# A change to a kernel

A Trainium2 kernel in raw Bass. Each change is traced through the code before it is run; then its result is given, and at the end why.

## The inputs

From the reference program:

~~~python
D_MODEL = 2048
BATCH = 1
SEQ = 256
DEPTH = 1
DEC_BATCH = 8
DEC_SEQ = 8
PAST_LEN = 256
PAGE_SIZE = 128
GLA_HEADS = 4
GLA_DK = 128
GLA_DV = 256
GLA_KW = GLA_HEADS * GLA_DK
GLA_VW = GLA_HEADS * GLA_DV
GLA_RANK = 16
GLA_TAU = 16.0
GLA_CHUNK = 64
FOX_HEADS = 8
FOX_DH = 128
FOX_W = FOX_HEADS * FOX_DH
FOX_BLOCK = 128
D_FF = ((8 * D_MODEL + 3 * 256 - 1) // (3 * 256)) * 256
EPS = 1e-6
IN_SPLITS = (GLA_KW, GLA_KW, GLA_VW, GLA_VW, GLA_RANK, FOX_W, FOX_W, FOX_W, FOX_HEADS, D_MODEL, D_MODEL)
D_IN = 2 * GLA_KW + 2 * GLA_VW + GLA_RANK + 3 * FOX_W + FOX_HEADS + 2 * D_MODEL
kernel_name = 'gla_fox_parallel_hybrid_step'
_drawn_inputs = setup_inputs
def setup_inputs(seed: int = 0) -> dict:
    key = jax.random.key(seed)
    ks = jax.random.split(key, 24)
    f32 = jnp.float32
    n_pages = PAST_LEN // PAGE_SIZE
    n_pool = (DEC_BATCH * n_pages * 5) // 4
    nrm = lambda k, shape, scale: jax.random.normal(k, shape, f32) * scale
    gain = lambda k, shape: 1.0 + 0.02 * jax.random.normal(k, shape, f32)
    page_table = jax.random.permutation(ks[6], n_pool)[: DEC_BATCH * n_pages].reshape(DEC_BATCH, n_pages).astype(jnp.int32)
    return {
        'x_prompt': nrm(ks[0], (BATCH, SEQ, D_MODEL), 1.0),
        'x_sample': nrm(ks[1], (DEC_BATCH, DEC_SEQ, D_MODEL), 1.0),
        'cache_k': nrm(ks[2], (DEPTH, n_pool, PAGE_SIZE, FOX_HEADS, FOX_DH), 1.0),
        'cache_v': nrm(ks[3], (DEPTH, n_pool, PAGE_SIZE, FOX_HEADS, FOX_DH), 1.0),
        'cache_lf': jax.nn.log_sigmoid(2.0 + jax.random.normal(ks[4], (DEPTH, n_pool, PAGE_SIZE, FOX_HEADS), f32)),
        'state_gla': nrm(ks[5], (DEPTH, DEC_BATCH, GLA_HEADS, GLA_DK, GLA_DV), 0.5),
        'page_table': page_table,
        'g_attn': gain(ks[7], (DEPTH, D_MODEL)),
        'w_in': nrm(ks[8], (DEPTH, D_MODEL, D_IN), D_MODEL ** -0.5),
        'w_gla_a2': nrm(ks[9], (DEPTH, GLA_RANK, GLA_KW), GLA_RANK ** -0.5),
        'b_gla_a': nrm(ks[10], (DEPTH, GLA_KW), 0.1),
        'b_fox_f': 2.0 + nrm(ks[11], (DEPTH, FOX_HEADS), 0.1),
        'g_gla_norm': gain(ks[12], (DEPTH, GLA_VW)),
        'w_pa': nrm(ks[13], (DEPTH, GLA_VW, D_MODEL), GLA_VW ** -0.5),
        'w_pb': nrm(ks[14], (DEPTH, FOX_W, D_MODEL), FOX_W ** -0.5),
        'w_o': nrm(ks[15], (DEPTH, D_MODEL, D_MODEL), D_MODEL ** -0.5),
        'g_ffn': gain(ks[16], (DEPTH, D_MODEL)),
        'w_gate': nrm(ks[17], (DEPTH, D_MODEL, D_FF), D_MODEL ** -0.5),
        'w_up': nrm(ks[18], (DEPTH, D_MODEL, D_FF), D_MODEL ** -0.5),
        'w_down': nrm(ks[19], (DEPTH, D_FF, D_MODEL), D_FF ** -0.5),
        'g_final': gain(ks[20], (D_MODEL,)),
    }
def setup_inputs(seed=0):
    import zlib
    import numpy as np
    out = dict(_drawn_inputs(seed))
    spreads = {}
    factors = {'g_gla_norm': 8.0, 'g_ffn': 4.158, 'g_final': 8.266, 'cache_lf': 3.441}
    for name, (base, spread) in spreads.items():
        noise = np.random.default_rng([zlib.crc32(name.encode()), seed]).standard_normal(out[name].shape)
        drawn = base * np.exp(spread * noise) if base else spread * noise
        out[name] = __import__('jax').numpy.asarray(drawn.astype(out[name].dtype))
    for name, factor in factors.items():
        out[name] = (out[name] * factor).astype(out[name].dtype)
    return out
~~~

## The kernel

This version passes the check below. Parts that the changes do not touch are left out, as marked.

~~~python
from contextlib import ExitStack
from itertools import product
import numpy as np
import concourse.bass as bass
from concourse import mybir
F32 = mybir.dt.float32
F32R = mybir.dt.float32r
I32 = mybir.dt.int32
I8 = mybir.dt.int8
ALU = mybir.AluOpType
ACT = mybir.ActivationFunctionType
AX = mybir.AxisListType.X
ds = bass.ds
P = 128
EPS = 1e-6
NEVER = -3.0e38
SLOTS = 4
LEAD = 2
UNIT = 8
D, SEQ, NB, NT = 2048, 256, 8, 8
SAMPLE = NB * NT
T = SEQ + SAMPLE
TT = T + SAMPLE
GH, DK, DV = 4, 128, 256
FH, DH = 8, 128
PAGE, PAGES, POOL = 128, 2, 20
RANK = 16
KT = D // P
VT = DV // P
# ... lines 30 to 37 left out
GR = GV + GH * DV
GA1 = GR + GH * DV
FQ = GA1 + RANK
FK = FQ + FH * DH
FV = FK + FH * DH
FF = FV + FH * DH
GATE_A = FF + FH
GATE_B = GATE_A + D
# ... lines 46 to 58 stand in the diff
J_CHUNK = 2 * CT + KT
V0, V1, Q, K, R0, R1, FOX, GATES = 0, 1, 2, 3, 4, 5, 6, 12
G_ATTN, G_FFN, G_FINAL, G_GLA, B_GLA, B_FOX = 0, KT, 2 * KT, 3 * KT, 3 * KT + GH * VT, 3 * KT + GH * VT + GH
FOX_AT = (21, 27)
# ... lines 63 to 69 stand in the diff
def bank_of(job):
    return FIRST_BANK.get(job, job % 2)
SIGNALS = """
half_landed_0 half_landed_1 half_landed_2 half_landed_3 half_landed_4 half_landed_5 half_landed_6 half_landed_7 weights_landed_0 weights_landed_1 weights_landed_2 weights_landed_3 pages_landed gains_landed a2_landed lf_past_landed
# ... lines 74 to 80 stand in the diff
gla_states_ready gla_states_s_ready gla_o_done gla_inter_done r_ready swish_exp_ready gla_squares
gla_mean_ready gla_rstd_rough gla_o_scaled gla_turned_back gla_out_ready gla_high_ready gla_low_ready gla_k_own_ready attn_zeroed own_rows_ready
# ... lines 83 to 96 left out
def hybrid_step(nc, xT, cache_kT, cache_v, cache_lf, state_gla, page_table, gains_in, w_gla_a2, w_narrow, w_project,
                w_merge, w_out, w_gate_up, w_down_a, w_down_b, yT, state_prompt, state_sample, kT, vT, lfT):
    with ExitStack() as ctx:
        def sb(name, shape, dt=F32):
            return ctx.enter_context(nc.sbuf_tensor(name, shape, dt))
# ... lines 102 to 108 left out
        gates = sb("gates", [P, 2 * KT, T])
# ... lines 110 to 117 left out
        def part(at, *shape, rows=P, start=0):
            n = 1
            for s in shape:
                n *= s
            v = area[start:start + rows, at:at + n]
            if len(shape) == 2:
                v = v.rearrange("p (a b) -> p a b", a=shape[0])
            return v
        x_raw = gates[:, 0:KT, :]
# ... lines 127 to 152 left out
        v_tok = part(4096, 4, DH)
        probs = part(4608, 3 * P)
        probs_t = part(4992, 3, P)
        probs_s = part(5376, 2, 2 * P + 32)
        o_s = part(4608, 2, DH)
        own_st = part(5632, 2, P, rows=32)
        probs_st = part(5888, 2 * PAGES, P)
# ... lines 160 to 165 left out
        scan_fox = spare[0:FH, 0:T]
        lf_past = spare[:, 320:448].rearrange("p (g n) -> p g n", g=PAGES)
# ... lines 168 to 173 stand in the diff
        ga1_parts = b_low[0:80, KT - 4, :]
        idle = b_low[:, 0:2, :].rearrange("p a b -> p (a b)")[:, 0:512]
        square = part(0, T)
        sum_sq = part(320, T)
        rstd = part(640, T)
        rtmp = part(960, T)
        mean = part(1280, T)
        gate_s = part(1600, T)
        silu_g = part(1920, T)
        up_s = part(2240, T)
        hidden = part(2560, T)
        ident = sb("ident", [P, P])
# ... lines 186 to 194 left out
        gains = sb("gains", [P, 61])
# ... lines 196 to 200 left out
        psum = ctx.enter_context(nc.psum_tensor("banks", [P, 8, 512], F32))
        def bank(b, a=0, n=512, rows=P):
            return psum[0:rows, b, a:a + n]
        def bank3(b, a, m, n, rows=P):
# ... lines 205 to 213 left out
        on = {name: ctx.enter_context(nc.semaphore(name)) for name in SIGNALS}
        landed = [on[f"weights_landed_{s}"] for s in range(SLOTS)]
# ... lines 216 to 218 left out
        def _(sp):
            def load(u, source):
                if u >= 2 * SLOTS:
                    sp.wait_ge(on["low_ready"], u - 2 * SLOTS + 1)
# ... lines 223 to 229 stand in the diff
                sp.dma_start(raw[:, u, cols], first_units[u][:, cols]).then_inc(half_landed[n], 16)
            load_half(0)
            for c in range(8):
# ... lines 233 to 238 stand in the diff
                for s in range(TURN_UNITS):
                    u = U_PROJECT + TURN_UNITS * i + s
                    if u > SLOTS:
                        load(u, w_project[u - U_PROJECT])
                    if i == 0 and 4 <= s < 12:
                        if s == 4:
                            sp.wait_ge(on["pages_landed"], 16)
                        for n in range(2 * (s - 4), 2 * (s - 4) + 2):
                            page.append(ds(sp.value_load(pages[0:1, n:n + 1], min_val=0, max_val=POOL - 1), 1))
                    if i == 0 and s == 12:
                        sp.wait_ge(on["x_squared"], KT // 2)
                        sp.wait_ge(on["x_low_ready"], KT)
                    if i == 0 and 12 <= s < 16:
                        for n in range(4 * (s - 12), 4 * (s - 12) + 4):
                            sp.dma_start(lf_past[:, n % PAGES, FH * (n // PAGES):FH * (n // PAGES) + FH], cache_lf[page[n], :, :].rearrange("o k h -> (o k) h")
                                         ).then_inc(on["lf_past_landed"], 16)
                    if s == 5:
                        sp.wait_ge(on["fox_pv_done"], 2 * i)
                        sp.dma_start(states_s, state_gla[:, i, :, :].rearrange("b k v -> k b v")
                                     ).then_inc(on["states_landed"], 16)
                    for j, at in enumerate((22, 27)):
                        if at <= s < at + 2:
                            if s == at and j == 0:
                                sp.wait_ge(on["gla_inter_done"], i + 1)
                                sp.wait_ge(on["gla_squares"], 4 * (i + 1))
                                sp.wait_ge(on["state_prompt_stored"], 16 * (i + 1))
                            if s == at and j == 1:
                                sp.wait_ge(on["fox_qk_done"], 2 * i + 1)
                            for n in range(8 * (s - at), 8 * (s - at) + 8):
                                sp.dma_start(keys[:, n, :], cache_kT[page[n], 2 * i + j, :, :].rearrange("o d k -> (o d) k")
                                             ).then_inc(on["keys_landed"], 16)
                    for j, (at, pieces) in enumerate(((25, 4), (32, 2))):
                        if at <= s < at + pieces:
                            if s == at and j == 0:
                                sp.wait_ge(on["state_sample_stored"], 16 * (i + 1))
                            if s == at and j == 1:
                                sp.wait_ge(on["fox_spv_done"], 2 * i + 1)
# ... lines 276 to 279 left out
            for s in range(2 * KT):
                load(U_MERGE + s, w_merge[s])
                if s == 27:
                    sp.wait_ge(on["merged_ready"], 4)
                    sp.dma_start(gates[:, 4:8, :], xT[:, 0:4, :]).then_inc(on["x_back_0"], 16)
                if s == 31:
                    sp.wait_ge(on["merged_ready"], 8)
                    sp.dma_start(gates[:, 12:16, :], xT[:, 4:8, :]).then_inc(on["x_back_1"], 16)
            for s in range(2 * KT):
                load(U_OUT + s, w_out[s])
                if s == 3:
                    sp.wait_ge(on["merged_ready"], 12)
                    sp.dma_start(gates[:, 20:24, :], xT[:, 8:12, :]).then_inc(on["x_back_2"], 16)
                if s == 7:
                    sp.wait_ge(on["merged_ready"], 16)
                    sp.dma_start(gates[:, 28:32, :], xT[:, 12:16, :]).then_inc(on["x_back_3"], 16)
# ... lines 296 to 301 left out
            for g in range(0, len(Y_PIECES), 2):
                m, n = Y_PIECES[g]
                sp.wait_ge(on[f"y_ready_{g}"], 1)
                sp.dma_start(yT[:, m:m + n, :], gates[:, tile_b(m):tile_b(m) + n, :]).then_inc(on["y_stored"], 16)
            sp.wait_ge(on["y_stored"], 16 * len(Y_PIECES))
        @block.gpsimd
        def _(pool):
            steps = [0]
            def link(instruction):
                steps[0] += 1
                instruction.then_inc(on["pool_steps"], 1)
                pool.wait_ge(on["pool_steps"], steps[0])
            pool.memset(idle.bitcast(F32), 1.0).then_inc(on["idle_ready"], 1)
            pool.memset(ones[:, :], 1.0).then_inc(on["ones_ready"], 1)
            link(pool.memset(ident[:, :], 0.0))
# ... lines 317 to 322 stand in the diff
            link(pool.affine_select(out=keep_p[0:CH, :], in_=keep_p[0:CH, :], compare_op=ALU.is_ge,
                                    fill=0.0, base=0, pattern=[[1, CH]], channel_multiplier=-1))
            for rows, at in ((P, CH + 32), (CH, 0)):
                keep = keep_s[0:rows, :]
# ... lines 327 to 336 left out
            link(pool.affine_select(out=causal[:, :], in_=causal[:, :], compare_op=ALU.is_ge, fill=NEVER,
                                    base=0, pattern=[[-1, P]], channel_multiplier=1))
            pool.wait_ge(on["x_low_ready"], KT)
            pool.wait_ge(on["x_squared"], KT // 2)
            pool.memset(w_a2, 0.0).then_inc(on["a2_zeroed"], 1)
            link(pool.memset(scan_gla, 1.0))
            link(pool.memset(scan_gla[:, 0:SEQ].rearrange("p (c t) -> p c t", t=CH)[:, :, 0:1], 0.0))
            pool.memset(scan_gla[:, SEQ:T].rearrange("p (c t) -> p c t", t=NT)[:, :, 0:1], 0.0
# ... lines 345 to 352 left out
            link(pool.affine_select(out=minus_head, in_=minus_head, compare_op=ALU.not_equal,
                                    fill=-1.0, base=-64, pattern=[[0, NB], [-1, FH]], channel_multiplier=1))
# ... lines 355 to 361 left out
            pool.sem_inc(on["constants_ready"], 1)
# ... lines 363 to 365 left out
            for head in range(FH):
                if head:
                    pool.wait_ge(on["fox_qk_done"], head)
                for at in (0, SAMPLE):
                    rows = slice(at, at + SAMPLE)
                    of_batches = ident[rows, rows].rearrange("p (a j h) -> p a j h", a=2, h=FH)[:, :, :, head:head + 1]
                    link(pool.tensor_copy(batch_rows[rows, :, :].rearrange("p a (j x) -> p a j x", j=4),
                                          of_batches.to_broadcast([SAMPLE, 2, 4, 32])))
                pool.sem_inc(on["batch_rows_ready"], 1)
# ... lines 375 to 380 left out
        def _(act):
            steps = [0]
            def link(instruction):
                steps[0] += 1
# ... lines 385 to 391 stand in the diff
                n = tiles_of(u) * P
                act.activation(high[:, u % SLOTS, 0:n], raw[:, u % SLOTS, 0:n], ACT.Copy).then_inc(on["high_ready"], 1)
# ... lines 394 to 397 left out
            def square_x(c):
                act.activation(squares_x[:, c, :], x_raw[:, 2 * c:2 * c + 2, :].rearrange("p a b -> p (a b)"), ACT.Square
                               ).then_inc(on["x_squared"], 1)
            def first_turn(s):
# ... lines 402 to 404 left out
                if s == 3:
                    act.wait_ge(on["a2_zeroed"], 1)
                    for r in range(3):
                        act.dma_start(w_a2[32 * r:32 * r + RANK, :], w_gla_a2[:, :]).then_inc(on["a2_landed"], 16)
# ... lines 409 to 460 left out
            def fox(i, j, step):
                head = 2 * i + j
                if step == -4:
                    act.wait_ge(on["jobs_read"], J_PROJECT + JOBS * i + FOX + 3 * j + 2)
                    act.dma_start(kT[head], fox_qkv[:, j, 1, :]).then_inc(on[f"kv_stored_{j}"], 16)
                if step == -2:
                    act.wait_ge(on["jobs_read"], J_PROJECT + JOBS * i + FOX + 3 * j + 3)
# ... lines 468 to 496 left out
            def sigmoid(g, half, read):
                act.wait_ge(on["jobs_read"], read)
# ... lines 499 to 508 left out
            def y_feature(m):
                act.wait_ge(on["resid_final"], m + 1)
                act.activation(square, gates[:, tile_a(m), :], ACT.Square).then_inc(on["y_square_ready"], 1)
                act.activation(gates[:, tile_b(m), :], gates[:, tile_a(m), :], ACT.Copy,
                               scale=gains[:, G_FINAL + m:G_FINAL + m + 1]).then_inc(on["y_feat_ready"], 1)
            act.preload_act_table_set("natural_log_exp_and_others")
            act.dma_start(gains[:, :], gains_in[:, :]).then_inc(on["gains_landed"], 16)
            act.dma_start(pages[:, :], page_table.rearrange("b g -> (b g)").rearrange("(o n) -> o n", o=1)
                          ).then_inc(on["pages_landed"], 16)
            def prepare_half(n):
                u, half = FIRST_HALVES[n]
                cols = slice(4 * P * half, 4 * P * half + 4 * P)
                act.wait_ge(half_landed[n], 16)
                act.activation(high[:, u, cols], raw[:, u, cols], ACT.Copy).then_inc(on["half_high_ready"], 1)
            prepare_half(0)
            act.wait_ge(on["gains_landed"], 16)
            for c in range(8):
                act.wait_ge(on[f"x_landed_{c}"], 16)
                for k in (2 * c, 2 * c + 1):
                    act.activation(a_high[:, k, :], x_raw[:, k, :], ACT.Copy, scale=gains[:, G_ATTN + k:G_ATTN + k + 1]
                                   ).then_inc(on["x_high_ready"], 1)
                if c < 7:
# ... lines 531 to 537 stand in the diff
                    for j, at in enumerate(FOX_AT):
                        fox(i, j, s - at)
            for s in range(2 * KT):
                prepare(U_MERGE + s + LEAD)
                if s < 4:
                    sigmoid(s, 0, J_PROJECT + TURNS * JOBS - 4)
                elif s < 8:
                    sigmoid(s - 4, 1, J_PROJECT + TURNS * JOBS)
                if s >= KT + 2:
                    merged_high(s - KT - 2)
            for s in range(2 * KT):
                prepare(U_OUT + s + LEAD)
# ... lines 550 to 578 left out
            act.activation(rstd, bank(2, 0, T), ACT.Ln, scale=1.0 / D, bias=eps[:, :]).then_inc(on["y_sum_read"], 1)
# ... lines 580 to 586 left out
        def _(dve):
            steps = [0]
            def link(instruction):
                steps[0] += 1
# ... lines 591 to 597 stand in the diff
                dve.tensor_tensor(low[:, u % SLOTS, 0:n], raw[:, u % SLOTS, 0:n], high[:, u % SLOTS, 0:n].bitcast(F32),
                                  ALU.subtract).then_inc(on["low_ready"], 1)
# ... lines 600 to 603 left out
                link(dve.tensor_tensor(y, y, t, ALU.mult))
# ... lines 605 to 611 stand in the diff
                    last = dve.tensor_tensor(v_f[:, k - V0, 0:T], out, rstd_x[:, :], ALU.mult)
                elif k == Q:
                    last = dve.scalar_tensor_tensor(out=q_dec, in0=out, scalar=DK ** -0.5, in1=q_dec if i else rstd_x[:, :],
                                                    op0=ALU.mult, op1=ALU.mult)
                elif k == K:
# ... lines 617 to 619 left out
                elif k in (R0, R1):
                    link(dve.tensor_tensor(silu_r[:, k - R0, :], out, rstd_x[:, :], ALU.mult))
                    dve.sem_inc(on["r_ready"], 1)
                    dve.sem_inc(on["jobs_read"], 1)
# ... lines 624 to 635 left out
                last.then_inc(on["jobs_read"], 1)
            def mean_of_x():
                dve.wait_ge(on["x_sum_spread"], 1)
                link(dve.tensor_scalar(mean_x, bank(7, 0, T), 1.0 / D, EPS, ALU.mult, ALU.add))
                dve.sem_inc(on["x_mean_ready"], 1)
            def first_turn(s):
# ... lines 642 to 647 left out
                                      ).then_inc(on["x_summed"], 1)
# ... lines 649 to 658 stand in the diff
                                      ).then_inc(on["z_all_ready"], 1)
# ... lines 660 to 664 left out
                if s == 9:
                    link(dve.tensor_tensor(z_row, psum[96:96 + FH, 6, 0:T], rstd_x[96:96 + FH, :], ALU.mult))
                    link(dve.tensor_scalar(z_row, z_row, gains[0:FH, B_FOX:B_FOX + 1], None, ALU.add))
                    dve.sem_inc(on["z_row_ready"], 1)
                if s == 10:
                    dve.wait_ge(on["a2_high_ready"], 1)
                    dve.wait_ge(on["ga1_high_ready"], 1)
                    dve.tensor_tensor(ga1_parts[32:32 + RANK, :], ga1[32:32 + RANK, :], ga1_parts[32:32 + RANK, :].bitcast(F32), ALU.subtract
# ... lines 673 to 675 left out
                if s == 12:
                    dve.wait_ge(on["e_row_ready"], 1)
                    link(dve.scalar_tensor_tensor(out=lf_rows, in0=z_row, scalar=0.0, in1=e_row, op0=ALU.min, op1=ALU.subtract))
                    dve.sem_inc(on["lf_rows_ready"], 1)
# ... lines 680 to 683 left out
                if s == 19:
                    dve.wait_ge(on["ident_ready"], 1)
# ... lines 686 to 699 left out
                    dve.tensor_copy(c_tok[:, :, :], bank3(2, 0, 4, FH)).then_inc(on["c_tok_read"], 1)
                if s in (23, 24, 25):
# ... lines 702 to 705 left out
                    if h == 3:
                        dve.wait_ge(on["a2_read"], 3)
                        dve.sem_inc(on["z_all_ready"], 1)
# ... lines 709 to 728 left out
            def gla(i, s):
                if s == (7 if i == 0 else 0):
# ... lines 731 to 737 left out
                    dve.sem_inc(on["to_end_ready"], 1)
                if s == (5 if i else 7):
# ... lines 740 to 742 left out
                    else:
                        dve.wait_ge(on["jobs_read"], J_PROJECT + Q + 1)
# ... lines 745 to 762 left out
                if s == 13:
# ... lines 764 to 769 left out
                    dve.sem_inc(on["gla_states_ready"], 1)
# ... lines 771 to 776 left out
                if s == 17:
                    dve.wait_ge(on["gla_squares"], 4 * i + 4)
                    link(dve.tensor_scalar(norm[:, 0, :], norm[:, 0, :], 1.0 / DV, EPS, ALU.mult, ALU.add))
                    dve.sem_inc(on["gla_mean_ready"], 1)
# ... lines 781 to 789 left out
                if s == 20:
# ... lines 791 to 798 left out
                    dve.sem_inc(on["gla_out_ready"], 1)
# ... lines 800 to 851 left out
            def gate_a_read(m):
                dve.wait_ge(on["sig_ready"], m // 4 + 1)
                dve.wait_ge(on["units_multiplied"], U_MERGE + m + 1)
                a = gates[:, tile_a(m), :]
                dve.tensor_tensor(a, bank((J_MERGE + m) % 2, 0, T), a, ALU.mult).then_inc(on["jobs_read"], 1)
            def gate_b_read(m):
                dve.wait_ge(on["sig_ready"], 4 + m // 4 + 1)
                dve.wait_ge(on["units_multiplied"], U_MERGE + KT + m + 1)
                a, b = gates[:, tile_a(m), :], gates[:, tile_b(m), :]
                link(dve.tensor_tensor(b, bank((J_MERGE + KT + m) % 2, 0, T), b, ALU.mult))
                dve.sem_inc(on["jobs_read"], 1)
                link(dve.tensor_tensor(a, a, b, ALU.add))
                dve.sem_inc(on["merged_ready"], 1)
# ... lines 865 to 868 left out
            def out_read(m):
                dve.wait_ge(on[f"x_back_{m // 4}"], 16)
                dve.wait_ge(on["units_multiplied"], U_OUT + 2 * m + 2)
                a, b = gates[:, tile_a(m), :], gates[:, tile_b(m), :]
                link(dve.tensor_tensor(a, bank((J_OUT + m) % 2, 0, T), b, ALU.add))
                dve.sem_inc(on["jobs_read"], 1)
                dve.sem_inc(on["resid_ready"], 1)
# ... lines 876 to 886 left out
            def down_read(c, m, final):
                dve.wait_ge(on["units_multiplied"], U_FFN + U_CHUNK * c + 4 * CT + 2 * m + 2)
                a = gates[:, tile_a(m), :]
                link(dve.tensor_tensor(a, bank((J_FFN + J_CHUNK * c + 2 * CT + m) % 2, 0, T), a, ALU.add))
                dve.sem_inc(on["jobs_read"], 1)
                if final:
                    dve.sem_inc(on["resid_final"], 1)
# ... lines 894 to 897 left out
            def prepare_half(n):
                u, half = FIRST_HALVES[n]
                cols = slice(4 * P * half, 4 * P * half + 4 * P)
                dve.wait_ge(on["half_high_ready"], n + 1)
                dve.tensor_tensor(low[:, u, cols], raw[:, u, cols], high[:, u, cols].bitcast(F32), ALU.subtract
                                  ).then_inc(on["half_low_ready"], 1)
            prepare_half(0)
            dve.wait_ge(on["gains_landed"], 16)
            for c in range(8):
                for k in (2 * c, 2 * c + 1):
                    dve.wait_ge(on["x_high_ready"], k + 1)
                    dve.scalar_tensor_tensor(out=a_low[:, k, :], in0=x_raw[:, k, :], scalar=gains[:, G_ATTN + k:G_ATTN + k + 1],
                                             in1=a_high[:, k, :].bitcast(F32), op0=ALU.mult, op1=ALU.subtract
# ... lines 911 to 925 stand in the diff
                        first_turn(s)
# ... lines 927 to 935 left out
            for s in range(2 * KT):
                prepare(U_MERGE + s + LEAD)
# ... lines 938 to 957 left out
            for c in range(CHUNKS):
                final = c == CHUNKS - 1
                for s in range(U_CHUNK):
                    prepare(U_FFN + U_CHUNK * c + s + LEAD)
                    if s == 0 and c == 0:
                        out_read(KT - 1)
                        scaled_low(KT - 1)
                        dve.sem_inc(on["sum_ready"], 1)
                    if s == 0 and c > 0:
                        down_read(c - 1, KT - 1, False)
                    if s == 2 and c == 0:
                        dve.wait_ge(on["sum_spread"], 1)
                        link(dve.tensor_scalar(mean, bank(2, 0, T), 1.0 / D, EPS, ALU.mult, ALU.add))
                        dve.sem_inc(on["ffn_mean_ready"], 1)
# ... lines 972 to 974 left out
                    if s < 4 * CT and s % 4 == 2:
                        f = s // 4
                        dve.wait_ge(on["units_multiplied"], U_FFN + U_CHUNK * c + 4 * f + 2)
                        link(dve.tensor_tensor(gate_s, bank((J_FFN + J_CHUNK * c + 2 * f) % 2, 0, T), rstd, ALU.mult))
                        dve.sem_inc(on["jobs_read"], 1)
                        dve.sem_inc(on["gate_ready"], 1)
                    if 4 <= s <= 4 * CT and s % 4 == 0:
                        f = s // 4 - 1
                        dve.wait_ge(on["units_multiplied"], U_FFN + U_CHUNK * c + 4 * f + 4)
                        link(dve.tensor_tensor(up_s, bank((J_FFN + J_CHUNK * c + 2 * f + 1) % 2, 0, T), rstd, ALU.mult))
                        dve.sem_inc(on["jobs_read"], 1)
                        dve.wait_ge(on["silu_ready"], c * CT + f + 1)
                        link(dve.tensor_tensor(hidden, silu_g, up_s, ALU.mult))
                        dve.sem_inc(on["hidden_ready"], 1)
# ... lines 989 to 996 left out
            dve.sem_inc(on["y_sum_ready"], 1)
# ... lines 998 to 1005 left out
            for g, (m, n) in enumerate(Y_PIECES):
                y = gates[:, tile_b(m):tile_b(m) + n, :]
                dve.tensor_tensor(y, y, rstd.unsqueeze(1).to_broadcast([P, n, T]), ALU.mult).then_inc(on[f"y_ready_{g}"], 1)
        @block.tensor
        def _(pe):
            def multiply(u, k0, x_high, x_low, b, first, last, ready=None, between=None):
                pe.wait_ge(on["low_ready"], u - SLOTS + 1)
                tiles = tiles_of(u)
                for n in range(tiles):
# ... lines 1015 to 1017 left out
                    w_high = high[:, u % SLOTS, n * P:(n + 1) * P]
                    w_low = low[:, u % SLOTS, n * P:(n + 1) * P]
# ... lines 1020 to 1023 left out
                    if n == tiles - 1:
                        done.then_inc(on["units_multiplied"], 1)
                    if between:
                        between(n)
            def turn(out, in_, rows, at=0):
                return pe.transpose(out, in_, ident[at:at + rows, at:at + rows])
# ... lines 1030 to 1035 stand in the diff
                    add(bank(7, 0, T), ones[:, :], gates[:, 16, :], start=True, stop=True).then_inc(on["x_sum_spread"], 1)
                if (s, n) in ((5, 6), (22, 4), (23, 4), (24, 4)):
                    h = (5, 22, 23, 24).index(s)
                    if h == 0:
                        pe.wait_ge(on["a2_landed"], 48)
                        pe.wait_ge(on["ga1_ready"], 1)
                        pe.matmul(bank(2, 0, T), w_a2[0:RANK, 0:DK], ga1[0:RANK, :], start=True, stop=True
# ... lines 1043 to 1051 left out
                if s == 18 and n == 4:
                    pe.wait_ge(on["ident_ready"], 1)
# ... lines 1054 to 1056 left out
                    for k in range(2):
                        turn(bank(2, FH * k, FH), c_rows[:, k * P:(k + 1) * P], FH, 64)
                    for a in range(2):
                        turn(bank(2, FH * (2 + a), FH), c_four[:, a, :], FH, 64)
                    minus = minus_head[64:64 + FH, :]
                    add(bank(3, 0, SAMPLE, SAMPLE), minus, c_rows[:, SEQ:T], start=True)
                    add(bank(3, SAMPLE, SEQ, SAMPLE), minus, c_rows[:, 0:SEQ], stop=True)
                    add(bank(2, 256, P, SAMPLE), lf_past[:, 0, :], later, start=True)
# ... lines 1065 to 1071 stand in the diff
                    for p in range(2):
                        cols = slice(p * P, (p + 1) * P)
# ... lines 1074 to 1079 left out
                    for c in range(NC):
                        half = slice(CH * (c % 2), CH * (c % 2) + CH)
                        cols = slice(c * CH, (c + 1) * CH)
                        add(psum[half, 4, CH * (c // 2):CH * (c // 2) + CH], k_inv[:, cols], q_dec[:, cols], start=True, stop=True)
                    for a in range(2):
                        q = q_dec[:, SEQ + 32 * a:SEQ + 32 * a + 32].unsqueeze(1).to_broadcast([P, 4, 32])
# ... lines 1086 to 1103 left out
                if s == 15 and n == 2:
# ... lines 1105 to 1115 left out
                    for m in range(2):
                        for r in range(4):
                            rows = slice(32 * r, 32 * r + 32)
# ... lines 1119 to 1129 left out
            def fox(i, j, step, n):
                q, k, v = (fox_qkv[:, j, t, :] for t in range(3))
                head = 2 * i + j
                if step == LOGITS_STEP[j] and n == 0:
# ... lines 1134 to 1136 left out
                    pe.wait_ge(on["jobs_read"], J_PROJECT + JOBS * i + FOX + 3 * j + 2)
# ... lines 1138 to 1155 left out
                if step == 0:
                    if n == 0:
                        pe.wait_ge(on["jobs_read"], J_PROJECT + JOBS * i + FOX + 3 * j + 3)
# ... lines 1159 to 1239 left out
            def warm(times, columns):
                for n in range(times):
# ... lines 1242 to 1249 stand in the diff
                    n = k % UNIT
# ... lines 1251 to 1253 left out
                    pe.matmul(bank(b, 0, T), w_high, a_low[:, k, :], start=False, stop=False, skip_group_check=True)
# ... lines 1255 to 1262 stand in the diff
                        pe.wait_ge(on["jobs_read"], FIRST_READ.get(job, job - 1))
                    multiply(u, (s % 2) * UNIT, a_high, a_low, bank_of(job), s % 2 == 0, s % 2 == 1,
                             between=lambda n: project_between(i, s, n))
            def fox_ready(k):
                if k == KT - 1:
                    pe.wait_ge(on["fox_out_read"], FH)
            pe.wait_ge(on["gla_low_ready"], TURNS)
            for m in range(2 * KT):
                job = J_MERGE + m
                pe.wait_ge(on["jobs_read"], job - 1)
# ... lines 1273 to 1278 left out
            for s in range(2 * KT):
                job = J_OUT + s // 2
                if s % 2 == 0:
                    pe.wait_ge(on["jobs_read"], job - 1)
# ... lines 1283 to 1290 left out
            for c in range(CHUNKS):
                for s in range(4 * CT):
                    job = J_FFN + J_CHUNK * c + s // 2
                    if s % 2 == 0:
                        pe.wait_ge(on["jobs_read"], job - 1)
# ... lines 1296 to 1299 left out
                for m in range(KT):
                    job = J_FFN + J_CHUNK * c + 2 * CT + m
                    pe.wait_ge(on["jobs_read"], job - 1)
# ... lines 1303 to 1309 left out
def _units(w, columns):
    out = []
    for c in columns:
        t = w[:, c:c + P].reshape(2, UNIT, P, P).transpose(0, 2, 1, 3)
        out.append(t.reshape(2, P, UNIT * P))
    return np.concatenate(out, axis=0)
def _lay_out(inputs):
    a = {name: np.asarray(v) for name, v in inputs.items()}
    x = np.concatenate([a["x_prompt"].reshape(SEQ, D), a["x_sample"].reshape(SAMPLE, D)], axis=0)
    w_in = a["w_in"][0]
    project = []
    for i in range(TURNS):
        project += [GV + DV * i, GV + DV * i + P, GQ + DK * i, GK + DK * i, GR + DV * i, GR + DV * i + P]
# ... lines 1323 to 1332 stand in the diff
    columns = [P * m for m in range(KT)]
    gate = _units(a["w_gate"][0], [P * f for f in range(FT)]).reshape(FT, 2, P, UNIT * P)
    up = _units(a["w_up"][0], [P * f for f in range(FT)]).reshape(FT, 2, P, UNIT * P)
    down = a["w_down"][0].reshape(CHUNKS, CT, P, KT, P).transpose(0, 3, 2, 1, 4)
    gains = np.zeros((P, 61), np.float32)
    for at, name in ((G_ATTN, "g_attn"), (G_FFN, "g_ffn"), (G_FINAL, "g_final"), (G_GLA, "g_gla_norm"), (B_GLA, "b_gla_a")):
        g = a[name].reshape(-1, P)
        gains[:, at:at + g.shape[0]] = g.transpose(1, 0)
    gains[0:FH, B_FOX] = a["b_fox_f"].reshape(FH)
    arrays = {
        "xT": x.reshape(T, KT, P).transpose(2, 1, 0),
# ... lines 1344 to 1346 left out
        "state_gla": a["state_gla"][0],
# ... lines 1348 to 1354 stand in the diff
        "w_gate_up": np.concatenate([gate, up], axis=1).reshape(4 * FT, P, UNIT * P),
        "w_down_a": down[:, :, :, 0:6, :].reshape(CHUNKS * KT, P, 6 * P),
        "w_down_b": down[:, :, :, 6:11, :].reshape(CHUNKS * KT, P, 5 * P),
    }
    return {f"in_{name}": np.ascontiguousarray(v) for name, v in arrays.items()}
def kernel(**inputs):
# ... lines 1361 to 1365 left out
    for n, shape in enumerate([(P, KT, T), (GH, DK, DV), (NB, GH, DK, DV), (FH, DH, T), (FH, DH, T), (FH, T)]):
# ... lines 1367 to 1380 left out
~~~

## The check

Each version is built for the chip and then run in the instruction-level simulator with its race detector on. The run must end, and the outputs must be finite and agree with the reference within bounds. A version can fail by a data race, a semaphore race, a deadlock, NaN or inf, wrong values, a read of memory that it has not written, or a refusal by the build. The simulator fills memory that was never written with NaN and refuses most reads of bytes that still belong to an earlier tile.

## Change 1, to the kernel above

~~~diff
--- before.py
+++ after.py
@@ -46,13 +46,13 @@
 D_IN = GATE_B + D
 TURNS, JOBS = GH, 20
 TURN_UNITS = 2 * JOBS
-U_PROJECT = 2
+U_PROJECT = 0
 U_MERGE = U_PROJECT + TURNS * TURN_UNITS
 U_OUT = U_MERGE + 2 * KT
 U_FFN = U_OUT + 2 * KT
 U_CHUNK = 4 * CT + 2 * KT
 UNITS = U_FFN + CHUNKS * U_CHUNK
-J_PROJECT = 1
+J_PROJECT = 0
 J_MERGE = J_PROJECT + TURNS * JOBS
 J_OUT = J_MERGE + 2 * KT
 J_FFN = J_OUT + KT
@@ -63,7 +63,7 @@
 LOGITS_STEP = (-1, -2)
 Y_PIECES = ((0, 4), (4, 4), (8, 4), (12, 4))
 FIRST_BANK = {J_PROJECT + Q: 3, J_PROJECT + K: 4}
-FIRST_READ = {J_PROJECT + Q: 0, J_PROJECT + K: 0, J_PROJECT + R0: 2, J_PROJECT + R1: 3}
+FIRST_READ = {J_PROJECT + Q: 0, J_PROJECT + K: 0, J_PROJECT + R0: 1, J_PROJECT + R1: 2}
 FIRST_HALVES = ((0, 0), (1, 0), (0, 1), (1, 1), (2, 0), (3, 0), (2, 1), (3, 1))
 def halves_until(u):
     return FIRST_HALVES.index((u, 1)) + 1
@@ -74,7 +74,7 @@
 x_landed_0 x_landed_1 x_landed_2 x_landed_3 x_landed_4 x_landed_5 x_landed_6 x_landed_7
 x_back_0 x_back_1 x_back_2 x_back_3 states_landed keys_landed values_landed
 state_prompt_stored state_sample_stored kv_stored_0 kv_stored_1 lf_stored y_stored
-half_high_ready half_low_ready high_ready low_ready units_multiplied jobs_read vector_steps scalar_steps pool_steps
+half_high_ready half_low_ready narrow_landed narrow_ready narrow_multiplied narrow_parts_ready sum_rows_ready narrow_summed high_ready low_ready units_multiplied jobs_read vector_steps scalar_steps pool_steps
 idle_ready ones_ready ident_ready constants_ready scan_ready x_high_ready x_low_ready x_squared x_summed x_sum_spread x_mean_ready x_rstd_rough
 z_row_ready e_row_ready lf_rows_ready ga1_ready a2_zeroed a2_high_ready ga1_high_ready a2_parts_ready a2_multiplied a2_read c_tok_read z_all_ready e_all_ready c_rows_ready bias_done head_rows_ready bias_ready batch_rows_ready
 to_end_ready decay_ready gla_turned gla_v_ready gla_attn_ready gla_states_done gla_intra_done gla_sample_done
@@ -168,6 +168,10 @@
         later = spare[:, 448:576]
         minus_head = spare[:, 896:960]
         c_four = spare[64:64 + FH, 960:1216].rearrange("p (a n) -> p a n", a=2)
+        narrow_raw = part(0, KT * 32)
+        narrow = part(1024, KT * 32)
+        sum_rows = part(1536, P)
+        narrow_parts = part(1664, T)
         w_a2 = spare[0:80, 1216:1728]
         ga1 = spare[0:80, 1728:2048]
         a2_parts = b_high[0:80, KT - 4:KT - 2, :].rearrange("p a b -> p (a b)")[:, 0:GH * DK]
@@ -223,7 +227,7 @@
                 else:
                     sp.wait_ge(on["half_low_ready"], halves_until(u - SLOTS))
                 sp.dma_start(raw[:, u % SLOTS, 0:tiles_of(u) * P], source).then_inc(landed[u % SLOTS], 16)
-            first_units = (w_narrow[0], w_project[0], w_narrow[1], w_project[1])
+            first_units = (w_project[0], w_project[2], w_project[1], w_project[3])
             def load_half(n):
                 u, half = FIRST_HALVES[n]
                 cols = slice(4 * P * half, 4 * P * half + 4 * P)
@@ -233,6 +237,7 @@
                 sp.dma_start(x_raw[:, 2 * c:2 * c + 2, :], xT[:, 2 * c:2 * c + 2, :]).then_inc(on[f"x_landed_{c}"], 16)
                 if c < 7:
                     load_half(c + 1)
+            sp.dma_start(narrow_raw, w_narrow[:, :]).then_inc(on["narrow_landed"], 16)
             load(SLOTS, w_project[SLOTS - U_PROJECT])
             page = []
             for i in range(TURNS):
@@ -317,6 +322,14 @@
             pool.affine_select(out=ident[:, :], in_=ident[:, :], compare_op=ALU.not_equal, fill=1.0, base=0,
                                pattern=[[-1, P]], channel_multiplier=1).then_inc(on["ident_ready"], 1)
             pool.memset(aux[:, 0:2 * CH + P], 0.0).then_inc(on["attn_zeroed"], 1)
+            pool.wait_ge(on["ident_ready"], 1)
+            link(pool.memset(sum_rows, 0.0))
+            for g in range(4):
+                rows = slice(32 * g, 32 * g + 32)
+                link(pool.tensor_copy(sum_rows[rows, 0:96].rearrange("p (r c) -> p r c", c=32)[:, :, 0:RANK],
+                                      ident[rows, 32 * g:32 * g + RANK].unsqueeze(1).to_broadcast([32, 3, RANK])))
+                link(pool.tensor_copy(sum_rows[rows, 96:96 + FH], ident[rows, 32 * g + RANK:32 * g + RANK + FH]))
+            pool.sem_inc(on["sum_rows_ready"], 1)
             link(pool.memset(keep_p[:, :], 1.0))
             link(pool.affine_select(out=keep_p[:, :], in_=keep_p[:, :], compare_op=ALU.is_ge,
                                     fill=0.0, base=CH, pattern=[[1, CH]], channel_multiplier=-1))
@@ -385,7 +398,7 @@
                 instruction.then_inc(on["scalar_steps"], 1)
                 act.wait_ge(on["scalar_steps"], steps[0])
             def prepare(u):
-                if u >= UNITS:
+                if u < SLOTS or u >= UNITS:
                     return
                 act.wait_ge(landed[u % SLOTS], 16 * (u // SLOTS))
                 act.wait_ge(on["units_multiplied"], u - SLOTS + 1)
@@ -531,7 +544,10 @@
                     prepare_half(c + 1)
             for i in range(TURNS):
                 for s in range(TURN_UNITS):
-                    prepare(U_PROJECT + TURN_UNITS * i + s + LEAD)
+                    if i == 0 and s < SLOTS:
+                        prepare((SLOTS, SLOTS + 1, 0, 0)[s])
+                    else:
+                        prepare(U_PROJECT + TURN_UNITS * i + s + LEAD)
                     if i == 0:
                         first_turn(s)
                     gla(i, s)
@@ -591,7 +607,7 @@
                 instruction.then_inc(on["vector_steps"], 1)
                 dve.wait_ge(on["vector_steps"], steps[0])
             def prepare(u):
-                if u >= UNITS:
+                if u < SLOTS or u >= UNITS:
                     return
                 dve.wait_ge(on["high_ready"], u - SLOTS + 1)
                 n = tiles_of(u) * P
@@ -605,7 +621,7 @@
             def log_sigmoid(z, e):
                 return dve.scalar_tensor_tensor(out=z, in0=z, scalar=0.0, in1=e, op0=ALU.min, op1=ALU.subtract)
             def job_read(i, k):
-                dve.wait_ge(on["units_multiplied"], U_PROJECT + TURN_UNITS * i + 2 * k + 2)
+                dve.wait_ge(on["units_multiplied"], max(SLOTS, U_PROJECT + TURN_UNITS * i + 2 * k + 2))
                 out = bank(bank_of(J_PROJECT + JOBS * i + k), 0, T)
                 if k in (V0, V1):
                     dve.tensor_tensor(v_f[:, k - V0, T:TT], out[:, SEQ:T], rstd_x[:, SEQ:T], ALU.mult)
@@ -649,10 +665,9 @@
                 if s == 4:
                     dve.wait_ge(on["x_rstd_rough"], 1)
                     refine(rstd_x[:, :], mean_x, tmp_x)
-                    dve.wait_ge(on["units_multiplied"], 3)
+                    dve.wait_ge(on["narrow_summed"], 1)
                     dve.tensor_tensor(ga1, bank(6, 0, T, 80), rstd_x[0:80, :], ALU.mult
                                       ).then_inc(on["ga1_ready"], 1)
-                    dve.sem_inc(on["jobs_read"], 1)
                 if s == 6:
                     dve.wait_ge(on["a2_multiplied"], 1)
                     dve.tensor_scalar(z_all[:, 0, :], bank(2, 0, T), gains[:, B_GLA:B_GLA + 1], None, ALU.add
@@ -911,15 +926,24 @@
                                              ).then_inc(on["x_low_ready"], 1)
                 if c < 7:
                     prepare_half(c + 1)
+            dve.wait_ge(on["narrow_landed"], 16)
+            dve.tensor_tensor(narrow.rearrange("p (k c) -> p k c", c=32), narrow_raw.rearrange("p (k c) -> p k c", c=32),
+                              gains[:, G_ATTN:G_ATTN + KT].unsqueeze(2).to_broadcast([P, KT, 32]), ALU.mult
+                              ).then_inc(on["narrow_ready"], 1)
             for i in range(TURNS):
                 for s in range(TURN_UNITS):
                     if i == 0 and s == 8:
                         job_read(0, K)
                     if i == 0 and s == 4:
+                        dve.wait_ge(on["narrow_multiplied"], 1)
+                        dve.tensor_copy(narrow_parts, bank(6, 0, T)).then_inc(on["narrow_parts_ready"], 1)
                         mean_of_x()
                     if i == 0 and s == 6:
                         first_turn(s)
-                    prepare(U_PROJECT + TURN_UNITS * i + s + LEAD)
+                    if i == 0 and s < SLOTS:
+                        prepare((SLOTS, SLOTS + 1, 0, 0)[s])
+                    else:
+                        prepare(U_PROJECT + TURN_UNITS * i + s + LEAD)
                     if s == 0 and i > 0:
                         job_read(i - 1, JOBS - 1)
                     if i == 0 and s == 4:
@@ -1030,6 +1054,10 @@
             def add(out, lhsT, rhs, start=False, stop=False):
                 return pe.matmul(out, lhsT, rhs, start=start, stop=stop, skip_group_check=True)
             def first_turn(s, n):
+                if s == 4 and n == 4:
+                    pe.wait_ge(on["sum_rows_ready"], 1)
+                    pe.wait_ge(on["narrow_parts_ready"], 1)
+                    add(bank(6, 0, T), sum_rows, narrow_parts, start=True, stop=True).then_inc(on["narrow_summed"], 1)
                 if s == 4 and n == 3:
                     pe.wait_ge(on["ones_ready"], 1)
                     pe.wait_ge(on["x_summed"], 1)
@@ -1065,7 +1093,7 @@
                     add(bank(2, 256, P, SAMPLE), lf_past[:, 1, :], ones[:, :])
                     add(bank(2, 256 + P, P, SAMPLE), lf_past[:, 1, :], later, stop=True).then_inc(on["bias_done"], 1)
             def gla(i, s, n):
-                if s == 9 and n == 1:
+                if (s, n) == ((9, 1) if i else (10, 1)):
                     pe.wait_ge(on["ident_ready"], 1)
                     pe.wait_ge(on["jobs_read"], J_PROJECT + JOBS * i + K + 1)
                     pe.wait_ge(on["fox_out_read"], 2 * i)
@@ -1242,8 +1270,8 @@
                     add(bank(7, 0, columns), idle[:, 0:P], idle[:, 0:columns], start=True, stop=True)
             warm(9, 512)
             warm(6, 256)
-            for c, narrow in product(range(KT // 2), (True, False)):
-                u, b = (2 * (c // 4), 6) if narrow else (2 * (c // 4) + 1, J_PROJECT % 2)
+            for c, j in product(range(KT // 2), range(2)):
+                u, b = 2 * (c // 4) + j, bank_of(J_PROJECT + j)
                 pe.wait_ge(on["half_low_ready"], FIRST_HALVES.index((u, c // 2 % 2)) + 1)
                 for k in (2 * c, 2 * c + 1):
                     pe.wait_ge(on["x_low_ready"], k + 1)
@@ -1255,8 +1283,13 @@
                     done = pe.matmul(bank(b, 0, T), w_low, a_high[:, k, :], start=False, stop=k == KT - 1, skip_group_check=True)
                     if n == UNIT - 1:
                         done.then_inc(on["units_multiplied"], 1)
+            pe.wait_ge(on["narrow_ready"], 1)
+            for k in range(KT):
+                rows = slice(32 * (k % 4), 32 * (k % 4) + 32)
+                last = add(psum[rows, 6, 0:T], narrow[:, 32 * k:32 * k + 32], x_raw[:, k, :], start=k < 4, stop=k >= KT - 4)
+            last.then_inc(on["narrow_multiplied"], 1)
             for i in range(TURNS):
-                for s in range(2 if i == 0 else 0, TURN_UNITS):
+                for s in range(SLOTS if i == 0 else 0, TURN_UNITS):
                     u = U_PROJECT + TURN_UNITS * i + s
                     job = J_PROJECT + JOBS * i + s // 2
                     if s % 2 == 0 and FIRST_READ.get(job, job - 1) and job > J_PROJECT + 1:
@@ -1323,10 +1356,9 @@
         for h in (2 * i, 2 * i + 1):
             project += [FQ + DH * h, FK + DH * h, FV + DH * h]
         project += [base + P * (4 * i + r) for base in (GATE_A, GATE_B) for r in range(4)]
-    narrow = np.zeros((D, P), np.float32)
-    narrow[:, 96:96 + FH] = w_in[:, FF:FF + FH]
-    for r in range(3):
-        narrow[:, 32 * r:32 * r + RANK] = w_in[:, GA1:GA1 + RANK]
+    narrow = np.zeros((KT, P, 32), np.float32)
+    narrow[:, :, 0:RANK] = w_in[:, GA1:GA1 + RANK].reshape(KT, P, RANK)
+    narrow[:, :, RANK:RANK + FH] = w_in[:, FF:FF + FH].reshape(KT, P, FH)
     def merge(w):
         return np.concatenate([w[:, P * m:P * m + P].reshape(UNIT, P, P).transpose(1, 0, 2).reshape(1, P, UNIT * P)
                                for m in range(KT)], axis=0)
@@ -1348,7 +1380,7 @@
         "page_table": a["page_table"],
         "gains": gains,
         "w_gla_a2": a["w_gla_a2"][0],
-        "w_narrow": _units(narrow, [0]),
+        "w_narrow": narrow.transpose(1, 0, 2).reshape(P, KT * 32),
         "w_project": _units(w_in, project),
         "w_merge": np.concatenate([merge(a["w_pa"][0]), merge(a["w_pb"][0])], axis=0),
         "w_out": _units(a["w_o"][0], columns),
~~~

### Trace

1. The diff, hunk by hunk.
- U_PROJECT goes 2→0, J_PROJECT 1→0. FIRST_READ becomes {Q:0, K:0, R0:1, R1:2}.
- Semaphores added: narrow_landed, narrow_ready, narrow_multiplied, narrow_parts_ready, sum_rows_ready, narrow_summed.
- New views in `area`: narrow_raw 0–511, narrow 1024–1535, sum_rows 1536–1663, narrow_parts 1664–1983.
- SP: first_units are now four project units; one narrow DMA is added.
- Pool: builds sum_rows from ident.
- ACT and DVE: `prepare` skips u < 4, with a new order for s < 4.
- DVE: job_read waits at least 4; first_turn(4) waits narrow_summed and drops one jobs_read increment; a scaling of narrow and a copy of bank 6 are added.
- PE: a summing matmul in first_turn; gla (9,1) becomes (10,1) in turn 0; the prologue multiplies V0 and V1; 16 narrow matmuls read `x_raw` into bank 6; turn 0 starts at s=4.
- Host: w_narrow becomes [128, 512].

2. Prologue units. Slots 0 to 3 hold w_project[0], [2], [1], [3]. For c=0, j=0: u=0, bank 0, k=0,1 (V0 first half). For c=0, j=1: u=1, bank 1 (V1 first half). For c=4: u=2 and 3, the second halves, k=8 upward. For c=7: half 7//2%2=1, so half_low_ready is 7 and 8. units_multiplied rises at k=7 and k=15 for each job, ending at 4. `max(SLOTS, ...)` makes V0 and V1 both wait for 4, so neither is read half-summed.

3. Does the preparation order still match the counters? At s=0 u=4, s=1 u=5, s=2 and s=3 give prepare(0), which returns, s=4 gives u=6, s=5 u=7. u=4 waits landed[0]≥16 and units_multiplied≥1; DVE waits high_ready≥1 and makes low_ready 1; PE unit 4 waits low_ready≥1. A middle unit, u=40: low_ready 37 on both sides. The last, u=UNITS-1, follows the same formula. The counts agree.

4. Bank reuse. Q (job 2) goes to bank 3 and K (job 3) to bank 4, with no jobs_read wait. R0 (job 4, bank 0) waits for 1 read, V0; R1 (job 5, bank 1) for 2. Job 6 waits for 5. The removed `dve.sem_inc(on["jobs_read"], 1)` matches J_PROJECT falling by one. The gla wait J_PROJECT+K+1 becomes 4. The parity of later jobs flips, but writer and reader both use job % 2.

5. Can s=4 deadlock? DVE waits narrow_multiplied, which PE raises before turn 0 and which needs narrow_ready, raised by DVE before its turn loop. DVE then raises narrow_parts_ready before `mean_of_x()`, whose x_sum_spread comes at PE (4,3). At (4,4) PE waits sum_rows_ready from Pool, whose only new wait is ident_ready. DVE's later narrow_summed is met from (4,4). PE unit 4 needs only prepare(4), done at s=0. At (10,1) PE needs low_ready for u=10, done at DVE s=8. The printed waits contain no cycle.

6. Values. narrow[p, 32k+c] times gains[p, k], against x_raw[p, k, t], contracts correctly. Groups k%4 land on partitions 0, 32, 64, 96. start=True for k<4 happens once per quadrant, and the Trainium skill's PSUM page says first_mm clears the bits per bank and quadrant, so the groups do not disturb each other. sum_rows gives rows 32r+j for r<3 and 96+h from ident blocks, as the readers of bank 6 expect. Columns 24–31 are zeros on the host, so every row of narrow_parts is defined.

7. Operands. The 32-row Pool copies stay in SBUF and are linked. DVE reads bank 6 alone into SBUF. PE overwrites bank 6 only after narrow_parts_ready, and DVE rereads only after narrow_summed. The area views are disjoint from each other; other users of area 0–1983 at this time stand in left-out lines.

8. The lengthened life of `x_raw`. Formerly its printed readers were ACT (x_high, x_squared) and DVE (x_low). Now PE reads `x_raw[:, k, :]` for k=0..15, after the whole prologue and after `pe.wait_ge(on["narrow_ready"], 1)`. Its data is present: PE has passed x_low_ready 16, which follows x_landed. Who writes those bytes next, and do they wait for narrow_multiplied?

9. Pool prints `pool.wait_ge(on["x_low_ready"], KT)`, `pool.wait_ge(on["x_squared"], KT // 2)`, then `pool.memset(w_a2, 0.0)` and the scan_gla memsets. SP repeats both waits at s=12 before its DMA into lf_past. w_a2 and lf_past are views of `spare`. Those two counters mean exactly that the squares and low parts have finished reading x_raw. Were spare over squares_x, the wait would have to be on x_summed; a_high and a_low stay live through the projections. So the waits indicate that spare lies on tiles of x_raw in `gates`. The definition of spare is left out, so this is inferred from the waits.

10. Is there another order between the narrow matmuls and Pool's memset? narrow_multiplied is waited only by DVE at s=4. x_low_ready 16 is raised before DVE even scales narrow. ACT's early prepares now ask only for units_multiplied 1 and 2, and s=2 and s=3 no longer prepare anything. The printed chain to x_squared 8 therefore never passes the narrow matmuls, which come after units_multiplied 4. Pool's sum_rows work is before its waits and depends only on ident. Pool may thus zero w_a2 and scan_gla, and ACT (after a2_zeroed at s=3) may start its DMA into w_a2, while PE still streams those x_raw tiles. Nothing printed orders that write after read.

11. Other late writers. The gates jobs of turn 0 come at s≥24, behind PE's own queue and units_multiplied, so they are safe. DVE's ga1 write follows narrow_summed, hence the narrow matmuls. SP's lf_past at s=12 carries only the two old waits directly, but its page wait and loads up to u=12 need low_ready 5, that is DVE prepare(8) at s=6, after narrow_multiplied; this one is ordered. Pool's memsets remain unordered.

12. Weighing. Counters, banks, arithmetic and legality close. The exposed place is PE's new read of `x_raw` against Pool's memsets in `spare`, guarded only by the older readers' counters. If the overlap is as the waits imply, the race detector should report it before any wrong `ga1` reaches an output. The forecast is a data race, with uncertainty because the placement of spare is not printed.

Verdict before the run: it fails with a data race (chance of passing: 29 in 100).

### Result

The version failed with a data race.

~~~text
RaceCondition: Single-core race (core 0)
WRITE(gates) without proper synchronization with prior op READ(gates) which is PE instruction #124, but this WRITE is only synchronized with PE instructions through #63.
Prior Instruction I-8608 :  PE Matmult out=[dt.float32@banks_set+3072:[[4096, 32], [1, 320]]] in=[dt.float32@gates_set+3840:[[10240, 128], [1, 320]], dt.float32@area_set+1408:[[6656, 128], [1, 32]]] start_tensor_calc=False stop_tensor_calc=True tile_size=(128, 32) tile_position=(0, 0) 
Current Instruction I-2667 :  PL Memset wait:S[x_squared]>=8 out=[dt.float32@gates_set+4096:[[10240, 80], [1, 512]]] mode=Const constant=0  update:S[a2_zeroed]++1
~~~

## Trying a fix

Steps 9 and 10 found it. `gates_set+3840` is tile 12 of `x_raw` (12 × 320), and `area_set+1408` is `narrow` for k = 12. The `w_a2` memset starts at 4096, inside that tile's end at 4160. Pool needs PE's completion, `narrow_multiplied`, before the memset.

~~~diff
--- before.py
+++ after.py
@@ -352,4 +352,5 @@
             pool.wait_ge(on["x_low_ready"], KT)
             pool.wait_ge(on["x_squared"], KT // 2)
+            pool.wait_ge(on["narrow_multiplied"], 1)
             pool.memset(w_a2, 0.0).then_inc(on["a2_zeroed"], 1)
             link(pool.memset(scan_gla, 1.0))
~~~

The wait orders the last narrow matmul before both `w_a2` and `scan_gla`, and through `a2_zeroed` before ACT's DMAs. SP's `lf_past` is already behind `low_ready` 5, and `ga1` behind `narrow_summed`. No cycle is visible: `sum_rows`, `ident` and `ones` come earlier on Pool, and `narrow_ready` needs nothing after this wait. The remaining risk is a second conflict over `area` in left-out lines, judged small. Chance of passing: 86 in 100.

The patched version passed the check.

The run confirms that the wait orders the `w_a2` memset behind PE's reads; the patched version was not run on a chip. The patch cures the fault. It gives up Pool's clearing of `w_a2` and `scan_gla`, and ACT's DMAs behind `a2_zeroed`, beside the narrow matmuls. No printed line shows another place to mend. That `area` holds no second conflict rests on left-out lines; the check reported none.

## Why change 1 failed

The completion of a new reader on another engine must be ordered before the overwrite, by a direct wait or through a chain of waits. The rule comes from the message and the Trainium skill's architecture page: engines run independently, and unsynchronised access to the same memory is a hazard. Before the change no printed PE line read `x_raw`, so Pool's two waits sufficed. `narrow_multiplied` covers all 16 reads, as matmuls complete in program order. A chip could zero x under the matmuls; not run.

The trace in hindsight. The trace's forecast was right. Steps 8 to 10 decided it. Step 9 inferred the placement of `spare` from waits, since its definition is left out; the message confirms it for `w_a2`, while `scan_gla` stays unplaced. Step 10's chain to `x_squared` 8 rested on left-out square calls; the printed s=3 wait and "through #63" bear it out.

Step 5 slips: "whose only new wait is ident_ready". The nine new `link` calls also wait for `pool_steps`, which Pool meets itself, so no cycle follows. Step 11's ordering of SP's `lf_past` holds through the loads alone: the page wait asks only for `pages_landed`, not for `low_ready`. The patched version passed without a wait added there.

To carry over. When a change gives a buffer a new reader on another engine, find every write that reuses those bytes and check that its waits, directly or through a chain, cover the new reader as well as the old ones.
